# A change to a kernel

A Trainium2 kernel in raw Bass. Each change is traced through the code before it is run; then its result is given, and at the end why.

## The inputs

From the reference program:

~~~python
D_MODEL = 1024
BATCH = 1
SEQ = 1024
DEPTH = 1
CHUNK = 64
N_META = 16
HEAD_DIM = 64
SB_HEADS = 8
SWA_HEADS = 8
SWA_KV_HEADS = 2
SWA_GROUP = SWA_HEADS // SWA_KV_HEADS
SB_WIDTH = SB_HEADS * HEAD_DIM
SWA_WIDTH = SWA_HEADS * HEAD_DIM
SWA_KV_WIDTH = SWA_KV_HEADS * HEAD_DIM
MIX_WIDTH = SB_WIDTH + SWA_WIDTH
IN_WIDTH = 3 * SB_WIDTH + SWA_WIDTH + 2 * SWA_KV_WIDTH
IN_SPLITS = (SB_WIDTH, 2 * SB_WIDTH, 3 * SB_WIDTH, 3 * SB_WIDTH + SWA_WIDTH,
             3 * SB_WIDTH + SWA_WIDTH + SWA_KV_WIDTH)
SB_BLOCK = 128
WINDOW = 128
WINDOW_CHUNKS = WINDOW // CHUNK
ROPE_THETA = 10000.0
PEER_HEADS = 8
PEER_N_KEYS = 128
PEER_N_EXPERTS = PEER_N_KEYS * PEER_N_KEYS
PEER_KEY_DIM = 128
PEER_HALF = PEER_KEY_DIM // 2
PEER_TOPK = 16
PEER_TOKEN_BLOCK = 128
RMS_EPS = 1e-6
kernel_name = 'hybrid_stickbreak_swa_sink_peer_block'
_drawn_inputs = setup_inputs
def setup_inputs(seed: int = 0) -> dict:
    key = jax.random.key(seed)
    ks = jax.random.split(key, 16)
    f32 = jnp.float32
    nrm = lambda k, shape, s: jax.random.normal(k, shape, f32) * s
    return {
        'x': nrm(ks[0], (BATCH, SEQ, D_MODEL), 1.0),
        'meta_tokens': nrm(ks[1], (N_META, D_MODEL), 1.0),
        'ln_mix': 1.0 + nrm(ks[2], (DEPTH, D_MODEL), 0.02),
        'w_in': nrm(ks[3], (DEPTH, D_MODEL, IN_WIDTH), D_MODEL ** -0.5),
        'sb_out_norm': 1.0 + nrm(ks[4], (DEPTH, SB_WIDTH), 0.02),
        'swa_out_norm': 1.0 + nrm(ks[5], (DEPTH, SWA_WIDTH), 0.02),
        'sinks': nrm(ks[6], (DEPTH, SWA_HEADS), 0.5),
        'w_out': nrm(ks[7], (DEPTH, MIX_WIDTH, D_MODEL), MIX_WIDTH ** -0.5),
        'ln_ffn': 1.0 + nrm(ks[8], (DEPTH, D_MODEL), 0.02),
        'peer_query': nrm(ks[9], (DEPTH, D_MODEL, PEER_HEADS * PEER_KEY_DIM), D_MODEL ** -0.5),
        'peer_sub_keys': nrm(ks[10], (DEPTH, PEER_HEADS, 2, PEER_N_KEYS, PEER_HALF), PEER_HALF ** -0.5),
        'expert_u': nrm(ks[11], (DEPTH, PEER_N_EXPERTS, D_MODEL), D_MODEL ** -0.5),
        'expert_v': nrm(ks[12], (DEPTH, PEER_N_EXPERTS, D_MODEL), 0.1),
        'final_norm': 1.0 + nrm(ks[13], (D_MODEL,), 0.02),
    }
def setup_inputs(seed=0):
    import zlib
    import numpy as np
    out = dict(_drawn_inputs(seed))
    spreads = {}
    factors = {'sb_out_norm': 17.387,
     'swa_out_norm': 16.875,
     'sinks': 8.0,
     'ln_ffn': 30.244,
     'final_norm': 7.559}
    for name, (base, spread) in spreads.items():
        noise = np.random.default_rng([zlib.crc32(name.encode()), seed]).standard_normal(out[name].shape)
        drawn = base * np.exp(spread * noise) if base else spread * noise
        out[name] = __import__('jax').numpy.asarray(drawn.astype(out[name].dtype))
    for name, factor in factors.items():
        out[name] = (out[name] * factor).astype(out[name].dtype)
    return out
~~~

## The kernel

This version passes the check below. Parts that the changes do not touch are left out, as marked.

~~~python
from contextlib import ExitStack
import numpy as np
import concourse.bass as bass
from concourse import mybir
F32 = mybir.dt.float32
U32 = mybir.dt.uint32
ALU = mybir.AluOpType
ACT = mybir.ActivationFunctionType
AX = mybir.AxisListType
P = 128
D = 1024
SEQ = 1024
META = 16
HD = 64
HEADS = 8
PAIRS = HEADS // 2
DC = D // P
NT = SEQ // P
L = SEQ + META
QKW = 3 * P
VW = HEADS * HD + P
CHUNK = 64
WIN = META + 3 * CHUNK
PREV = META + CHUNK
KCOLS = META + CHUNK + SEQ
EPS = 1e-6
QSCALE = HD ** -0.5
NKEYS = 128
NEXP = NKEYS * NKEYS
TOPK = 16
PH = 8
K = PH * TOPK
NEG = -1e30
NB = 8
GRP = 2
NG = K // GRP
SEGS = []
_at = 0
for _a0, _na in ((0, 1), (1, 1), (2, 1), (3, 1), (4, 1), (5, 3), (8, 8)):
    _nb = TOPK // (_a0 + 1)
    SEGS.append((_a0, _na, _nb, _at))
    _at += _na * _nb
NC = _at
def units_of(first, end):
    units = []
    for j in list(range(NT - 1, -1, -1)) + [NT]:
        t = max(P * j if j < NT else 0, first)
        while t < end:
            w = min(512 - t % 512, end - t)
            units += [(j, t, w, 0), (j, t, w, 1)]
            t += w
    return units
LAST = PAIRS - 1
EARLY, LATE = units_of(0, 512), units_of(512, SEQ)
LAST_TO = 512 + P
LAST_EARLY, LAST_LATE = units_of(0, LAST_TO), units_of(LAST_TO, SEQ)
assert PAIRS * P == 512 and [u[::3] for u in LATE] == [u[::3] for u in LAST_LATE]
def late_list(b):
    return LAST_LATE if isinstance(b, int) and b == LAST else LATE
SPANS = ((0, 512), (512, 512), (SEQ, META))
KEY_BANKS = (2, 3, 6, 7)
AHEAD = 2
ZB = 4
SPB = 4
assert len(EARLY) % 2 == 0
LATE_AT = [34 + 5 * _u // 4 for _u in range(len(LATE))]
NL = len(LATE)
HEAD_AT = (0, 2, 4, 5, 7, 9, 10)
LKB = 6
NLADD = sum(u[0] < NT for u in LATE)
def adds(units):
    return sum(u[0] < NT for u in units)
def late_units(group):
    return [u for u, at in enumerate(LATE_AT) if at == group]
C_ID, C_TRI, C_ONES, C_M01, C_MNEG, C_PERM = (P * i for i in range(6))
C_IOTA = 6 * P
C_WM = C_IOTA + NC
C_GAIN = C_WM + 2 * WIN
C_LNM = C_GAIN + 8
C_ALL = C_LNM + DC
class Own:
    def __init__(self, engine, semaphore):
        self.engine, self.semaphore, self.n = engine, semaphore, 0
    def link(self, instruction):
        self.n += 1
        instruction.then_inc(self.semaphore, 1)
        self.engine.wait_ge(self.semaphore, self.n)
    def settle(self):
        if self.n:
            self.engine.wait_ge(self.semaphore, self.n)
            self.engine.sem_clear(self.semaphore)
            self.n = 0
def block_program(nc, x, meta, w_pair, w_v, w_kb, consts, rope_cs, w_out, sinks, ln_ffn, fnorm,
                  w_query, keys_t, experts, out):
    with ExitStack() as ctx:
        def sb(name, words):
            return ctx.enter_context(nc.sbuf_tensor(name, [P, words], F32))
        def sem(name):
            return ctx.enter_context(nc.semaphore(name))
        def scratch(name, shape):
            return nc.dram_tensor(name, shape, F32, kind="Internal").ap()
        def parts(region, sizes):
            at, views = 0, []
            for words in sizes:
                views.append(region[:, at:at + words])
                at += words
            return views
        def grid(view, a):
            return view.rearrange("p (a n) -> p a n", a=a)
        ps = ctx.enter_context(nc.psum_tensor("ps", [P, 8, 512], F32))
        cst = sb("cst", C_ALL)
        ident = cst[:, C_ID:C_ID + P]
        negtri = cst[:, C_TRI:C_TRI + P]
        negones = cst[:, C_ONES:C_ONES + P]
        mask01 = cst[:, C_M01:C_M01 + P]
        maskneg = cst[:, C_MNEG:C_MNEG + P]
        perm = cst[:, C_PERM:C_PERM + P]
        iota = cst[:, C_IOTA:C_IOTA + NC]
        winmask = grid(cst[:, C_WM:C_WM + 2 * WIN], 2)
        mixgain = cst[:, C_GAIN:C_GAIN + 8]
        lnmix = cst[:, C_LNM:C_LNM + DC]
        sinkb = sb("sinkb", HEADS)
        lnb = sb("lnb", D)
        fnb = sb("fnb", D)
        keysT = grid(sb("keysT", PH * NKEYS), PH)
        r_uv = sb("r_uv", NB * 2 * D)
        uv = grid(r_uv[:, :], NB)
        xnT_v, vall_v, xt_v = parts(r_uv, [DC * L, (NT + 1) * VW, 2 * D])
        xnT, vall, xt = grid(xnT_v, DC), grid(vall_v, NT + 1), grid(xt_v, 2)
        r_wo = sb("r_wo", DC * D)
        wout = grid(r_wo[:, :], DC)
        wpair_v, wkb_v, xTc_v, vpair_v = parts(r_wo, [DC * QKW, DC * P, 2 * D, (NT + 1) * P])
        wpair, wkb = grid(wpair_v, DC), grid(wkb_v, DC)
        xTc = xTc_v.rearrange("p (u c n) -> p u c n", u=2, c=DC)
        vpair = grid(vpair_v, NT + 1)
        r_wq = sb("r_wq", DC * D)
        wq = grid(r_wq[:, :], DC)
        wv_v, cos, sin = parts(r_wq, [DC * VW, L, L])
        wv = grid(wv_v, DC)
        hncur = sb("hncur", D)
        h2cur = sb("h2cur", D)
        vprev = sb("vprev", P)
        kbcur = sb("kbcur", WIN)
        small = sb("small", 64)
        r_wk = sb("r_wk", 13216)
        (pT_v, ssb_v, sq_v, qT_v, hs, hnn, in_v, topv_v, topi_v, topf_v, cs_v, ci_v,
         lw1_v, tops_v, pos_v, posf_v, idxf, idxn, gn, actv, gel, idxcur, gcur, diag_v) = parts(r_wk, [
             2048, 2048, D, D, D, D, 512 + P + 512, 256, 256, 256, PH * NC, PH * NC,
             512, K, K, K, K, K, K, K, K, K, K, 4 * P])
        pT = pT_v.rearrange("p (a h n) -> p a h n", a=2, h=8)
        s_all = grid(pT_v, 2 * PH)
        ssb = grid(ssb_v[:, 0:HEADS * WIN], HEADS)
        sq = grid(sq_v, 8)
        hnT = grid(sq_v, DC)
        half = TOPK // 2 * NC
        eq_pT, eq_first = (
            [grid(view[:, at:at + half], TOPK // 2) for at in (0, step)]
            for view, step in ((pT_v, PH * NKEYS), (sq_v, half)))
        qT = grid(qT_v, PH)
        ob = grid(qT_v[:, 0:512], 4)
        qb_v, vown, oa_v = parts(in_v, [512, P, 512])
        qb = grid(qb_v, 4)
        oa = grid(oa_v, 4)
        topv, topf = grid(topv_v, 16), grid(topf_v, 16)
        topi = grid(topi_v.bitcast(U32), 16)
        cs, ci = grid(cs_v, PH), grid(ci_v, PH)
        tops, posf = grid(tops_v, PH), grid(posf_v, PH)
        pos = grid(pos_v.bitcast(U32), PH)
        idxf3, gn3, gcur3 = grid(idxf, PH), grid(gn, PH), grid(gcur, PH)
        idxn_u, idxcur_u = idxn.bitcast(U32), idxcur.bitcast(U32)
        diag = grid(diag_v, 4)
        lq, *lkv = parts(in_v, [512] + [2 * P] * 2)
        lkv += parts(sq_v, [2 * P] * (LKB - 2))
        lsp_v, lacc_v = parts(ssb_v, [2 * 512, 2 * 512])
        lsp, lacc = grid(lsp_v, 2), grid(lacc_v, 2)
        laz, lw0_v = parts(qT_v, [512, 512])
        lw = (lw0_v, lw1_v)
        (qpair, kpair, ropx, ropt, az_v, sp_v, w_v2, acc_v, oT) = parts(r_wk, [
            SEQ, L, L, L, 2 * 512, SPB * 512, 2 * 512, 2 * SEQ, SEQ])
        az, sp, wb, acc = grid(az_v, 2), grid(sp_v, SPB), grid(w_v2, 2), grid(acc_v, 2)
        nssq, nr = small[:, 0:2], small[:, 2:4]
        mx, nmx, se, rs, rden = (small[:, 4 + 8 * i:12 + 8 * i] for i in range(5))
        r2 = small[:, 44:46]
        r3 = small[:, 46:48]
        r4 = small[:, 48:50]
        gsum = small[:, 50:58]
        onecol = small[:, 58:59]
        epscol = small[:, 59:60]
        newton = small[:, 60:64]
        qb_dram = scratch("qb_dram", [P, PAIRS, SEQ])
        kb_dram = scratch("kb_dram", [P, KCOLS])
        vb_dram = scratch("vb_dram", [CHUNK + SEQ, P])
        oa_dram = scratch("oa_dram", [P, PAIRS, SEQ])
        lq_dram = scratch("lq_dram", [P, PAIRS, 512])
        lkv_dram = scratch("lkv_dram", [P, PAIRS, NT, 2 * P])
        lkm_dram = scratch("lkm_dram", [P, PAIRS, META])
        lvm_dram = scratch("lvm_dram", [META, PAIRS, P])
        consts_in, side_in, wv_in, wkb_in = sem("consts_in"), sem("side_in"), sem("wv_in"), sem("wkb_in")
# ... lines 199 to 231 left out
        head_ready, head_in, head_exp = sem("head_ready"), sem("head_in"), sem("head_exp")
        rows_in = [sem(f"rows_in{i}") for i in range(NB)]
        idx_ready, dotted, gelu_ready, diag_ready, rows_used = (
            sem("idx_ready"), sem("dotted"), sem("gelu_ready"), sem("diag_ready"), sem("rows_used"))
        h2_copied, h2_free, h3_ready, h3_squared, out_ready, out_done = (
            sem("h2_copied"), sem("h2_free"), sem("h3_ready"), sem("h3_squared"), sem("out_ready"),
            sem("out_done"))
# ... lines 239 to 242 left out
        def gate(eng, name, semaphore, value):
            eng.wait_ge(semaphore, value)
            eng.sem_inc(passed[name], 1)
        N_SIDE = 4
        block = ctx.enter_context(nc.Block())
        @block.sync
        def _(sp_eng):
            e = sp_eng
            e.dma_start(xt[:, 0, :], x[0:P, :]).then_inc(x_in[0], 16)
            e.dma_start(cst[:, :], consts).then_inc(consts_in, 16)
            e.dma_start(xt[:, 1, :], x[P:2 * P, :]).then_inc(x_in[1], 16)
            e.dma_start(wv[:, :, :], w_v).then_inc(wv_in, 16)
            e.dma_start(wkb[:, :, :], w_kb).then_inc(wkb_in, 16)
            e.dma_start(r_wq[:, DC * VW:DC * VW + 2 * L], rope_cs).then_inc(wkb_in, 16)
            e.dma_start(wpair[:, :, :], w_pair[0]).then_inc(wpair_in, 16)
            with nc.sync.Fori(1, NT // 2) as m:
# ... lines 259 to 310 left out
            def load_tile(t):
# ... lines 312 to 315 left out
                e.dma_start(vown[:, :], vb_dram[bass.ds(t * P + CHUNK, P), :]).then_inc(tile_in, 16)
                e.dma_start(hs[:, :], x[cols, :]).then_inc(tile_in, 16)
                if isinstance(t, int) and t == 0:
                    e.wait_ge(oa_out, 16 * PAIRS)
# ... lines 320 to 364 left out
        def _(pool):
# ... lines 366 to 368 left out
            def keep_xT(n, u, rows):
                gate(pool, "pool", xT_ready, n + 1 + AHEAD)
                g.tensor_copy(xnT[:, :, bass.ds(n * P, rows)], xTc[:, u, :, 0:rows]).then_inc(xT_kept, 1)
# ... lines 372 to 405 left out
            def gathers_of(b, late=False):
                for k in range(K):
# ... lines 408 to 413 left out
                    g.indirect_dma_start(uv[:, k % NB, :], None, experts,
                                         bass.IndirectOffsetOnAxis(idxcur_u[:, k:k + 1], 0)
                                         ).then_inc(rows_in[k % NB], 16)
                    if late and k % GRP == GRP - 1:
                        for u in late_units(k // GRP - 6):
# ... lines 419 to 426 left out
        def _(act):
# ... lines 428 to 434 left out
            def log_exp_table():
                act.sem_inc(passed["act"], 1)
                a.preload_act_table_set("natural_log_exp_and_others")
            def rsqrt_mean(r, sums, n):
                log_exp_table()
                link(a.activation(r, sums, ACT.Ln, scale=1.0 / n, bias=epscol[0:r.shape[0], :]))
                return a.activation(r, r, ACT.Exp, scale=-0.5)
            act.wait_ge(eps_set, 1)
            def front(n, u, rows, m):
                act.wait_ge(x_in[u], 16 * m + 16)
                link(a.activation((hncur, h2cur)[u][0:rows, :], xt[0:rows, u, :], ACT.Square,
                                  accum_out=nssq[0:rows, u:u + 1]))
                rsqrt_mean(nr[0:rows, u:u + 1], nssq[0:rows, u:u + 1], D).then_inc(squared, 1)
            def back(n, u, rows):
                act.wait_ge(v_summed, n + 1 + AHEAD)
                a.activation(vall[0:rows, bass.ds(n, 1), 0:512], ps[0:rows, 4 + 2 * u:5 + 2 * u, :], ACT.Copy)
                a.activation(vall[0:rows, bass.ds(n, 1), 512:VW], ps[0:rows, 5 + 2 * u:6 + 2 * u, 0:P], ACT.Copy
                             ).then_inc(v_kept, 1)
# ... lines 453 to 478 left out
                def logs(u):
                    j, t0, w, h = units[u]
                    r = P if j < NT else META
                    act.wait_ge(abs_ready, ub + u + 1)
                    link(a.activation(az[0:r, u % 2, 0:w], az[0:r, u % 2, 0:w], ACT.Exp, scale=-1.0))
                    a.activation(az[0:r, u % 2, 0:w], az[0:r, u % 2, 0:w], ACT.Ln, bias=1.0).then_inc(log_ready, 1)
                def weights(u):
                    j, t0, w, h = units[u]
                    r = P if j < NT else META
                    gate(act, "act", w_used, ub + u + 1)
                    act.wait_ge(tri_done, ub + u + 1)
                    a.activation(wb[0:r, u % 2, 0:w], ps[0:r, u % ZB, 0:w], ACT.Exp).then_inc(w_ready, 1)
# ... lines 491 to 508 left out
            def late_weights(b, u):
                j, t0, w, h = late_list(b)[u]
                r = P if j < NT else META
                if u >= 2:
                    gate(act, "act", lw_used, NL * b + u - 1)
                act.wait_ge(ltri_done, NL * b + u + 1)
                a.activation(lw[u % 2][0:r, 0:w], ps[0:r, 2 + u % ZB, 0:w], ACT.Exp).then_inc(lw_ready, 1)
            def tile_step(step, t):
                if step == "exp":
                    act.wait_ge(max_ready, t + 1)
                    for h in range(HEADS):
                        a.activation(ssb[:, h, :], ssb[:, h, :], ACT.Exp, bias=nmx[:, h:h + 1],
                                     accum_out=rs[:, h:h + 1])
                    a.activation(se, se, ACT.Exp).then_inc(exp_ready, 1)
                elif step == "pT":
                    for i in range(2):
                        act.wait_ge(pt_done, 4 * t + i + 1)
                        last = a.activation(pT[0:PREV, 0, 4 * i:4 * i + 4, :],
                                            grid(ps[0:PREV, 2 + i, :], 4), ACT.Copy)
                    last.then_inc(pt_kept_a, 1)
                elif step == "ob":
                    act.wait_ge(oa_in, 16 * t + 16)
                    a.activation(sq[:, 0:4, :], oa[:, :, :], ACT.Square)
                    act.wait_ge(ob_done, t + 1)
                    a.activation(sq[:, 4:8, :], grid(ps[:, 6, :], 4), ACT.Square)
                    a.activation(ob[:, :, :], grid(ps[:, 6, :], 4), ACT.Copy).then_inc(ob_ready, 1)
                elif step == "h2sq":
                    act.wait_ge(h2_ready, t + 1)
                    link(a.activation(hnn[:, :], hs[:, :], ACT.Square, accum_out=r3[:, 0:1]))
                    rsqrt_mean(r3[:, 1:2], r3[:, 0:1], D).then_inc(h2_squared, 1)
                elif step == "r2":
                    act.wait_ge(ssq_done, t + 1)
                    rsqrt_mean(r2, ps[:, 7, 0:2], HEADS * HD).then_inc(r2_ready, 1)
                elif step == "hnT":
                    for i in range(2):
                        act.wait_ge(hnT_done, 2 * t + i + 1)
                        a.activation(hnT[:, 4 * i:4 * i + 4, :], grid(ps[:, 2 + i, :], 4), ACT.Copy
                                     ).then_inc(hnT_kept, 1)
                elif step == "qT":
                    for i in range(2):
                        act.wait_ge(qT_done, PH * t + 4 * i + 4)
                        a.activation(qT[:, 4 * i:4 * i + 4, :], grid(ps[:, 4 + i, :], 4), ACT.Copy
                                     ).then_inc(qT_kept, 1)
                elif step == "keys":
                    for i, bank in enumerate(KEY_BANKS):
                        act.wait_ge(key_done, 4 * t + i + 1)
                        a.activation(s_all[:, 4 * i:4 * i + 4, :], grid(ps[:, bank, :], 4), ACT.Copy
                                     ).then_inc(key_kept, 1)
                elif step == "gexp":
                    act.wait_ge(gate_in, t + 1)
                    a.activation(gn, gn, ACT.Exp).then_inc(gate_exp, 1)
            def head_gates(h):
                act.wait_ge(head_in, h + 1)
                a.activation(gn3[:, h, :], gn3[:, h, :], ACT.Exp).then_inc(head_exp, 1)
            at = {7: "exp", 10: "pT", 13: "ob", 15: "r2", 20: "h2sq", 23: "hnT", 32: "qT", 34: "keys", 58: "gexp"}
            for step in at.values():
                if step == "gexp":
                    head_gates(0)
                else:
                    tile_step(step, 0)
                if step == "ob":
                    act.wait_ge(wout_in, 16)
                    for c in range(2 * PAIRS):
                        last = a.activation(wout[:, c, :], wout[:, c, :], ACT.Copy, scale=mixgain[:, c:c + 1])
                    last.then_inc(wout_scaled, 1)
            def experts_of(b, more, late=False):
                for n in range(NG):
                    act.wait_ge(dotted, K * b + GRP * (n + 1))
                    a.activation(gel[:, GRP * n:GRP * n + GRP], actv[:, GRP * n:GRP * n + GRP], ACT.Gelu
                                 ).then_inc(gelu_ready, 1)
                    if isinstance(b, int) and b == 0 and n - 1 in HEAD_AT:
                        head_gates(1 + HEAD_AT.index(n - 1))
                    if more and n in at:
                        tile_step(at[n], b + 1)
                    if late and (late_units(n - 4) or late_units(n - 2)):
                        log_exp_table()
                        for u in late_units(n - 4):
                            late_weights(b, u)
                        for u in late_units(n - 2):
                            late_logs(b, u)
                act.wait_ge(h3_ready, b + 1 + 1)
                link(a.activation(hncur[:, :], h2cur[:, :], ACT.Square, accum_out=r4[:, 0:1]))
                rsqrt_mean(r4[:, 1:2], r4[:, 0:1], D).then_inc(h3_squared, 1)
            own.settle()
            experts_of(0, True, True)
# ... lines 594 to 604 left out
        def _(dve):
# ... lines 606 to 615 left out
            v.memset(onecol, 1.0)
            v.memset(epscol, EPS).then_inc(eps_set, 1)
            dve.wait_ge(consts_in, 16)
            def polish(r, sums, n):
                rows, w = r.shape
                m, q = (newton[0:rows, w * i:w * i + w] for i in range(2))
                v.tensor_scalar(m, sums, 1.0 / n, EPS, ALU.mult, ALU.add)
                link(v.tensor_tensor(q, r, r, ALU.mult))
                link(v.tensor_tensor(q, q, m, ALU.mult))
                link(v.tensor_scalar(q, q, -0.5, 1.5, ALU.mult, ALU.add))
                link(v.tensor_tensor(r, r, q, ALU.mult))
            def front(n, u, rows):
                dve.wait_ge(squared, n + 1)
                polish(nr[0:rows, u:u + 1], nssq[0:rows, u:u + 1], D)
                v.tensor_scalar(xt[0:rows, u, :], xt[0:rows, u, :], nr[0:rows, u:u + 1], None, ALU.mult
                                ).then_inc(scaled, 1)
# ... lines 632 to 653 left out
            def rotate(bank, c0, w):
                cols = slice(c0, c0 + w)
                v.tensor_tensor(ropt[:, cols], ps[:, bank, 0:w], sin[:, cols], ALU.mult)
                link(v.tensor_tensor(ropx[:, cols], ropx[:, cols], cos[:, cols], ALU.mult))
                return v.tensor_tensor(ropx[:, cols], ropx[:, cols], ropt[:, cols], ALU.add)
# ... lines 659 to 662 left out
            def pair(hp, units):
# ... lines 664 to 667 left out
                def magnitude(u):
                    j, t0, w, h = units[u]
                    r = P if j < NT else META
                    if u >= 2:
                        dve.wait_ge(sp_ready, ub + u - 1)
                    dve.wait_ge(z_ready, ub + u + 1)
                    v.tensor_scalar(az[0:r, u % 2, 0:w].bitcast(U32), ps[0:r, u % ZB, 0:w].bitcast(U32),
                                    0x7FFFFFFF, None, ALU.bitwise_and).then_inc(abs_ready, 1)
                def softplus(u):
                    j, t0, w, h = units[u]
# ... lines 678 to 702 left out
            def late_softplus(b, u):
# ... lines 704 to 710 left out
                if t0 == P * j:
                    link(i)
                    i = v.tensor_tensor(lsp[:, u % 2, 0:P], lsp[:, u % 2, 0:P], mask01, ALU.mult)
                i.then_inc(lsp_ready, 1)
            def top16(values, places, scores, rows):
# ... lines 716 to 722 left out
                    last = v.match_replace(scores[:, row, :], values[:, row, 0:8], scores[:, row, :], -3e38)
                link(last)
                for row in rows:
                    last = v.max(values[:, row, 8:16], scores[:, row, :])
                link(last)
                for row in rows:
                    last = v.max_index(places[:, row, 8:16], values[:, row, 8:16], scores[:, row, :])
                link(last)
            dve.wait_ge(side_in, 16 * N_SIDE)
            def tile_step(step, t):
                if step == "mask":
                    dve.wait_ge(score_done, t + 1)
                    m = winmask[:, 0 if isinstance(t, int) and t == 0 else 1, :]
                    for i in range(4):
                        last = v.tensor_tensor(ssb[:, 2 * i:2 * i + 2, :], grid(ps[:, 2 + i, 0:2 * WIN], 2),
                                               m.unsqueeze(1).to_broadcast([P, 2, WIN]), ALU.add)
                    link(last)
                    link(v.tensor_reduce(mx, ssb[:, :, :], AX.X, ALU.max))
                    link(v.tensor_tensor(mx, mx, sinkb[:, :], ALU.max))
                    v.tensor_tensor(se, sinkb[:, :], mx, ALU.subtract)
                    v.tensor_scalar(nmx, mx, -1.0, None, ALU.mult).then_inc(max_ready, 1)
                elif step == "norm":
                    dve.wait_ge(exp_ready, t + 1)
                    link(v.tensor_tensor(rden, rs, se, ALU.add))
                    link(v.reciprocal(rden, rden))
                    v.tensor_tensor(ssb[:, :, :], ssb[:, :, :], rden.unsqueeze(2).to_broadcast([P, HEADS, WIN]),
                                    ALU.mult).then_inc(p_ready, 1)
                elif step == "pT":
                    for i in range(2):
                        dve.wait_ge(pt_done, 4 * t + i + 3)
                        last = v.tensor_copy(pT[:, 1, 4 * i:4 * i + 4, :], grid(ps[:, 4 + i, :], 4))
                    last.then_inc(pt_kept_v, 1)
                elif step == "r2":
                    dve.wait_ge(r2_ready, t + 1)
                    polish(r2, ps[:, 7, 0:2], HEADS * HD)
                elif step == "h2":
                    dve.wait_ge(mix_done, 4 * t + 4)
                    hg = grid(hs, 2)
                    link(v.scalar_tensor_tensor(out=hg, in0=ps[:, 2:4, :], scalar=r2[:, 0:1], in1=hg,
                                                op0=ALU.mult, op1=ALU.add))
                    v.scalar_tensor_tensor(out=hg, in0=ps[:, 4:6, :], scalar=r2[:, 1:2], in1=hg,
                                           op0=ALU.mult, op1=ALU.add).then_inc(h2_ready, 1)
                elif step == "hn":
                    dve.wait_ge(h2_squared, t + 1)
                    polish(r3[:, 1:2], r3[:, 0:1], D)
                    v.scalar_tensor_tensor(out=hnn, in0=hs, scalar=r3[:, 1:2], in1=lnb[:, :],
                                           op0=ALU.mult, op1=ALU.mult).then_inc(hn_ready, 1)
                elif step[0] == "cands":
                    heads = slice(4 * step[1], 4 * step[1] + 4)
                    second = slice(PH + 4 * step[1], PH + 4 * step[1] + 4)
                    v.tensor_copy(topf[:, second, :], topi[:, second, :])
                    link(v.tensor_copy(topf[:, heads, :], topi[:, heads, :]))
                    link(v.tensor_scalar(topf[:, heads, :], topf[:, heads, :], float(NKEYS), None, ALU.mult))
                    for both, into in ((topv, cs), (topf, ci)):
                        for a0, na, nb, at in SEGS:
                            last = v.tensor_tensor(
                                into[:, heads, at:at + na * nb].rearrange("p h (a b) -> p h a b", a=na),
                                both[:, heads, a0:a0 + na].unsqueeze(3).to_broadcast([P, 4, na, nb]),
                                both[:, second, 0:nb].unsqueeze(2).to_broadcast([P, 4, na, nb]), ALU.add)
                    link(last)
                elif step == "gate":
                    v.tensor_tensor(gn3, tops[:, :, :], tops[:, :, 0:1].to_broadcast([P, PH, TOPK]),
                                    ALU.subtract).then_inc(gate_in, 1)
                    link(v.tensor_copy(idxn_u, idxf))
                elif step == "routed":
                    dve.wait_ge(gate_exp, t + 1)
                    link(v.tensor_reduce(gsum, gn3, AX.X, ALU.add))
                    link(v.reciprocal(gsum, gsum))
                    v.tensor_tensor(gn3, gn3, gsum.unsqueeze(2).to_broadcast([P, PH, TOPK]), ALU.mult
                                    ).then_inc(routed, 1)
                    v.tensor_copy(idxcur_u[:, 0:K // 2], idxn_u[:, 0:K // 2]).then_inc(idx_ready, 1)
                elif step[0] == "top":
                    if step[1] == 0:
                        gate(dve, "dve", key_kept, 4 * t + 4)
                    top16(topv, topi, s_all, (step[1], PH + step[1]))
                elif step[0] == "pick":
                    h = step[1]
                    eq = eq_first if isinstance(t, int) and t == 0 else eq_pT
                    top16(tops, pos, cs, (h,))
                    link(v.tensor_copy(posf[:, h, :], pos[:, h, :]))
                    for k in range(TOPK):
                        last = v.scalar_tensor_tensor(out=eq[2 * k // TOPK][:, k % (TOPK // 2), :], in0=iota, scalar=posf[:, h, k:k + 1],
                                                      in1=ci[:, h, :], op0=ALU.is_equal, op1=ALU.mult,
                                                      accum_out=idxf3[:, h, k:k + 1])
                    link(last)
            at = {6: "mask", 8: "norm", 11: "pT", 16: "r2", 19: "h2", 21: "hn", 40: ("cands", 0),
                  49: ("cands", 1), 57: "gate", 59: "routed"}
            for h in range(4):
                at.update({36 + h: ("top", h), 41 + 2 * h: ("pick", h), 42 + 2 * h: ("top", 4 + h),
                           50 + 2 * h: ("pick", 4 + h)})
            def head_experts(h):
                tile_step(("pick", h), 0)
                v.tensor_copy(idxcur_u[:, TOPK * h:TOPK * h + TOPK], idxf3[:, h, :]).then_inc(head_ready, 1)
                v.tensor_tensor(gn3[:, h, :], tops[:, h, :], tops[:, h, 0:1].to_broadcast([P, TOPK]),
                                ALU.subtract).then_inc(head_in, 1)
            def head_gates(h):
                dve.wait_ge(head_exp, h + 1)
                link(v.tensor_reduce(gsum[:, h:h + 1], gn3[:, h, :], AX.X, ALU.add))
                link(v.reciprocal(gsum[:, h:h + 1], gsum[:, h:h + 1]))
                link(v.tensor_scalar(gcur3[:, h, :], gn3[:, h, :], gsum[:, h:h + 1], None, ALU.mult))
            for n in sorted(at):
                if at[n] == ("pick", 0):
                    head_experts(0)
                elif at[n][0] != "pick" and at[n] not in ("gate", "routed"):
                    tile_step(at[n], 0)
            link(v.tensor_copy(hncur[:, :], hnn))
            head_gates(0)
            def experts_of(b, more, late=False):
                first = isinstance(b, int) and b == 0
                if not first:
                    v.tensor_copy(idxcur_u[:, K // 2:K], idxn_u[:, K // 2:K]).then_inc(idx_ready, 1)
                    v.tensor_copy(hncur[:, :], hnn)
                    dve.wait_ge(routed, b + 1 + 1)
                    link(v.tensor_copy(gcur, gn))
                for n in range(NG + 1):
                    if n < NG:
                        for k in range(GRP * n, GRP * n + GRP):
                            dve.wait_ge(rows_in[k % NB], (16 * K // NB) * b + 16 * (k // NB + 1))
                            v.tensor_tensor_reduce(uv[:, k % NB, 0:D], uv[:, k % NB, 0:D], hncur[:, :], 1.0, 0.0,
                                                   ALU.mult, ALU.add, actv[:, k:k + 1]).then_inc(dotted, 1)
                    if n == 2:
                        dve.wait_ge(h2_free, b + 1)
                        v.tensor_copy(h2cur[:, :], hs).then_inc(h2_copied, 1)
                    if n > 0:
                        m = n - 1
                        dve.wait_ge(rows_used, K * b + GRP * m + GRP - 4 + NB)
                        dve.wait_ge(gelu_ready, NG * b + m + 1)
                        for k in range(GRP * m, GRP * m + GRP):
                            v.tensor_scalar(diag[:, k % 4, :], ident, gel[:, k:k + 1], gcur[:, k:k + 1],
                                            ALU.mult, ALU.mult).then_inc(diag_ready, 1)
                    if late:
                        for u in late_units(n - 3):
                            late_softplus(b, u)
                        if n == LATE_AT[-1] + 6:
                            dve.wait_ge(lw_used, NL * b + NL)
                            c = late_list(b)[-1][1] - 512
                            v.tensor_copy(laz[:, c:512], ps[:, 6, c:512]).then_inc(lo_ready, 1)
                    if first and n in HEAD_AT:
                        head_experts(1 + HEAD_AT.index(n))
                    if first and n - 2 in HEAD_AT:
                        head_gates(1 + HEAD_AT.index(n - 2))
                    if more and n in at:
                        tile_step(at[n], b + 1)
                dve.wait_ge(rows_used, K * b + K + NB)
                hg = h2cur[:, :].rearrange("p (a n) -> p a n", a=2)
                v.tensor_tensor(hg, ps[:, 0:2, :], hg, ALU.add).then_inc(h3_ready, 1)
                dve.wait_ge(h3_squared, b + 1)
                polish(r4[:, 1:2], r4[:, 0:1], D)
                v.scalar_tensor_tensor(out=h2cur[:, :], in0=h2cur[:, :], scalar=r4[:, 1:2], in1=fnb[:, :],
                                       op0=ALU.mult, op1=ALU.mult).then_inc(out_ready, 1)
            own.settle()
            experts_of(0, True, True)
# ... lines 875 to 885 left out
        def _(pe):
# ... lines 887 to 891 left out
            def front(n, u, rows):
                pe.wait_ge(xT_ready, n + 1)
                pe.wait_ge(scaled, n + 1)
                for c in range(DC):
                    last = t_.transpose(ps[:, 2 * u + c // 4, P * (c % 4):P * (c % 4) + rows],
                                        xt[0:rows, u, P * c:P * c + P], ident[0:rows, 0:rows])
                last.then_inc(turned, 1)
            def back(n, u, rows):
                pe.wait_ge(v_kept, n + 1)
                pe.wait_ge(xT_ready, n + 1 + AHEAD)
                for bank, c0, w in ((4 + 2 * u, 0, 512), (5 + 2 * u, 512, P)):
                    for c in range(DC):
                        last = t_.matmul(ps[0:rows, bank, 0:w], xTc[:, u, c, 0:rows], wv[:, c, c0:c0 + w],
                                         start=c == 0, stop=c == DC - 1)
                last.then_inc(v_summed, 1)
# ... lines 907 to 948 left out
                def scores(u):
                    j, t0, w, h = units[u]
                    r = P if j < NT else META
                    rows = slice(HD * h, HD * h + HD)
                    gate(pe, "pe", w_ready, ub + (u + 1 if u >= ZB else ZB))
                    t_.matmul(ps[0:r, u % ZB, 0:w], kpair[rows, P * j:P * j + r], qpair[rows, t0:t0 + w],
                              start=True, stop=False, skip_group_check=True).then_inc(z_ready, 1)
# ... lines 956 to 973 left out
                def weigh(u):
                    j, t0, w, h = units[u]
                    r = P if j < NT else META
                    first = not any(x[3] == h and x[1] // 512 == t0 // 512 for x in units[:u])
                    gate(pe, "pe", w_ready, ub + u + 1 + ZB)
                    t_.matmul(ps[HD * h:HD * h + HD, 6 + t0 // 512, t0 % 512:t0 % 512 + w],
                              vpair[0:r, j, HD * h:HD * h + HD], wb[0:r, u % 2, 0:w], start=first,
                              stop=j == NT, skip_group_check=True).then_inc(w_used, 1)
# ... lines 982 to 1027 left out
            def late_weigh(b, u):
                j, t0, w, h = late_list(b)[u]
                i, r, c = NT - 1 - j if j < NT else NT, (P if j < NT else META), t0 - 512
                gate(pe, "pe", lw_ready, NL * b + u + 1)
                t_.matmul(ps[HD * h:HD * h + HD, 6, c:c + w], lkv[i % LKB][0:r, P + HD * h:P + HD * h + HD],
                          lw[u % 2][0:r, 0:w], start=u < 2, stop=j == NT, skip_group_check=True
                          ).then_inc(lw_used, 1)
            pe.wait_ge(side_in, 16 * N_SIDE)
            def tile_step(step, t):
# ... lines 1037 to 1077 left out
                elif step == "hnT":
                    pe.wait_ge(hn_ready, t + 1)
                    for c in range(DC):
                        last = t_.transpose(ps[:, 2 + c // 4, P * (c % 4):P * (c % 4) + P], hnn[:, P * c:P * c + P],
                                            ident)
                        if c % 4 == 3:
                            last.then_inc(hnT_done, 1)
                elif step[0] == "query":
                    h = step[1]
                    if h == 0:
                        pe.wait_ge(wq_in, 16)
                        pe.wait_ge(hnT_kept, 2 * t + 2)
                    for c in range(DC):
                        last = t_.matmul(ps[:, 4 + h // 4, P * (h % 4):P * (h % 4) + P], wq[:, c, P * h:P * h + P],
                                         hnT[:, c, :], start=c == 0, stop=c == DC - 1)
                    last.then_inc(qT_done, 1)
                elif step == "keys":
# ... lines 1095 to 1099 left out
                                             keysT[rows, 4 * (i % 2) + h, :], start=True, stop=True)
                        last.then_inc(key_done, 1)
            at = {4: "scores", 9: "pT", 12: "pv", 13: "ssq", 22: "hnT", 33: "keys"}
            at.update({14 + i: ("mix", i) for i in range(4)})
            at.update({24 + i: ("query", i) for i in range(PH)})
            for n in sorted(at):
                tile_step(at[n], 0)
            def experts_of(b, more, late=False):
                for n in range(NG):
                    for k in range(GRP * n, GRP * n + GRP):
                        if k == 0:
                            pe.wait_ge(h3_ready, b + 1)
                        pe.wait_ge(diag_ready, K * b + k + 1)
                        for i in range(2):
                            last = t_.matmul(ps[:, i, :], diag[:, k % 4, :],
                                             uv[:, k % NB, D + 512 * i:D + 512 * i + 512], start=k == 0,
                                             stop=k == K - 1)
                        last.then_inc(rows_used, 1)
                    if more and n in at:
                        tile_step(at[n], b + 1)
                    if late:
                        for u in late_units(n - 2):
                            late_later(b, u)
                        for u in late_units(n - 4):
                            late_weigh(b, u)
                        for u in late_units(n):
                            late_scores(b, u)
# ... lines 1127 to 1132 left out
def constants():
    f = np.float32
    s, t = np.arange(P)[:, None], np.arange(P)[None, :]
    c = np.zeros((P, C_ALL), f)
    c[:, C_ID:C_ID + P] = s == t
    c[:, C_TRI:C_TRI + P] = -(s >= t).astype(f)
    c[:, C_ONES:C_ONES + P] = -1
    c[:, C_M01:C_M01 + P] = s < t
    c[:, C_MNEG:C_MNEG + P] = np.where(s < t, 0, NEG)
    c[:, C_PERM:C_PERM + P] = s == (t // HD) * HD + (t + HD // 2) % HD
    c[:, C_IOTA:C_IOTA + NC] = np.arange(NC)
    part = np.concatenate([[0] * META, [1] * CHUNK, [2] * CHUNK, [3] * CHUNK])[None, :]
    chunk = s // CHUNK
    seen = (part == 0) | (part == 1 + chunk) | (part == 2 + chunk)
    c[:, C_WM:C_WM + WIN] = np.where(seen & (part != 1), 0, NEG)
    c[:, C_WM + WIN:C_WM + 2 * WIN] = np.where(seen, 0, NEG)
    return c
def rope_table():
    f = np.float32
    half = HD // 2
    freq = f(10000.0) ** (-np.arange(half, dtype=f) / f(half))
    position = np.concatenate([np.arange(META, L), np.arange(META)]).astype(f)
    angle = (position[None, :] * np.tile(freq, P // half)[:, None]).astype(f)
    sign = np.where(np.arange(P) % HD < half, f(-1), f(1))[:, None]
    return np.concatenate([np.cos(angle), sign * np.sin(angle)], axis=1).astype(f)
def kernel(x, meta_tokens, ln_mix, w_in, sb_out_norm, swa_out_norm, sinks, w_out, ln_ffn, peer_query,
           peer_sub_keys, expert_u, expert_v, final_norm):
    from concourse import bacc
    from concourse.bass_utils import run_bass_kernel_spmd
    def rows(w):
        return w.reshape(-1, P, w.shape[-1]).transpose(1, 0, 2)
    w_in, w_out = np.asarray(w_in)[0], np.asarray(w_out)[0]
    width = HEADS * HD
    order = np.arange(width).reshape(2, PAIRS, HD).transpose(1, 0, 2).reshape(-1)
    qa, ka, va, qb, kb, vb = np.split(w_in, [width, 2 * width, 3 * width, 4 * width, 4 * width + P], axis=1)
    qb = qb[:, order]
    w_pair = np.stack([rows(np.concatenate([m[:, P * i:P * i + P] for m in (qa, ka, qb)], axis=1))
                       for i in range(PAIRS)])
    w_out = np.concatenate([w_out[:width], w_out[width:][order]])
    gains = np.concatenate([np.asarray(sb_out_norm)[0], np.asarray(swa_out_norm)[0][order]])
    consts = constants()
    consts[:, C_GAIN:C_GAIN + 8] = gains.reshape(8, P).T
    consts[:, C_LNM:C_LNM + DC] = np.asarray(ln_mix)[0].reshape(DC, P).T
    keys_t = np.asarray(peer_sub_keys)[0].transpose(1, 3, 0, 2).reshape(P, PH, NKEYS)
    given = [
        ("x", np.asarray(x)[0]), ("meta", np.asarray(meta_tokens)), ("w_pair", w_pair),
        ("w_v", rows(np.concatenate([va, vb], axis=1))), ("w_kb", rows(kb)), ("consts", consts),
        ("rope_cs", rope_table()), ("w_out", rows(w_out)), ("sinks", np.asarray(sinks)[0]),
        ("ln_ffn", np.asarray(ln_ffn)[0]), ("fnorm", np.asarray(final_norm)),
# ... lines 1182 to 1186 left out
    for name, array in given:
        arrays["in_" + name] = np.ascontiguousarray(array)
        args.append(nc.dram_tensor("in_" + name, array.shape, F32, kind="ExternalInput").ap())
    out = nc.dram_tensor("result", (SEQ, D), F32, kind="ExternalOutput").ap()
# ... lines 1191 to 1194 left out
~~~

## The check

Each version is built for the chip and then run in the instruction-level simulator with its race detector on. The run must end, and the outputs must be finite and agree with the reference within bounds. A version can fail by a data race, a semaphore race, a deadlock, NaN or inf, wrong values, a read of memory that it has not written, or a refusal by the build. The simulator fills memory that was never written with NaN and refuses most reads of bytes that still belong to an earlier tile.

## Change 1, to the kernel above

~~~diff
--- before.py
+++ after.py
@@ -33,6 +33,7 @@
 NEG = -1e30
 NB = 8
 GRP = 2
+HALF = P // GRP
 NG = K // GRP
 SEGS = []
 _at = 0
@@ -77,7 +78,8 @@
 C_WM = C_IOTA + NC
 C_GAIN = C_WM + 2 * WIN
 C_LNM = C_GAIN + 8
-C_ALL = C_LNM + DC
+C_ID64 = C_LNM + DC
+C_ALL = C_ID64 + HALF
 class Own:
     def __init__(self, engine, semaphore):
         self.engine, self.semaphore, self.n = engine, semaphore, 0
@@ -119,6 +121,7 @@
         winmask = grid(cst[:, C_WM:C_WM + 2 * WIN], 2)
         mixgain = cst[:, C_GAIN:C_GAIN + 8]
         lnmix = cst[:, C_LNM:C_LNM + DC]
+        ident64 = cst[:, C_ID64:C_ID64 + HALF]
         sinkb = sb("sinkb", HEADS)
         lnb = sb("lnb", D)
         fnb = sb("fnb", D)
@@ -137,16 +140,17 @@
         wq = grid(r_wq[:, :], DC)
         wv_v, cos, sin = parts(r_wq, [DC * VW, L, L])
         wv = grid(wv_v, DC)
-        hncur = sb("hncur", D)
+        hnrep_v = sb("hnrep", GRP * D)
+        hnrep, hncur = grid(hnrep_v[:, :], GRP), hnrep_v[:, 0:D]
         h2cur = sb("h2cur", D)
         vprev = sb("vprev", P)
         kbcur = sb("kbcur", WIN)
         small = sb("small", 64)
-        r_wk = sb("r_wk", 13216)
-        (pT_v, ssb_v, sq_v, qT_v, hs, hnn, in_v, topv_v, topi_v, topf_v, cs_v, ci_v,
-         lw1_v, tops_v, pos_v, posf_v, idxf, idxn, gn, actv, gel, idxcur, gcur, diag_v) = parts(r_wk, [
-             2048, 2048, D, D, D, D, 512 + P + 512, 256, 256, 256, PH * NC, PH * NC,
-             512, K, K, K, K, K, K, K, K, K, K, 4 * P])
+        r_wk = sb("r_wk", 12576)
+        (pT_v, ssb_v, sq_v, qT_v, hs, hnn, in_v, topv_v, topf_v, cs_v, ci_v,
+         lw1_v, tops_v, posf_v, idxf, gn, actv, idxcur, gcur, diag_v) = parts(r_wk, [
+             2048, 2048, D, D, D, D, 512 + P + 512, 256, 256, PH * NC, PH * NC,
+             512, K, K, K, K, K, K, K, NB * HALF])
         pT = pT_v.rearrange("p (a h n) -> p a h n", a=2, h=8)
         s_all = grid(pT_v, 2 * PH)
         ssb = grid(ssb_v[:, 0:HEADS * WIN], HEADS)
@@ -162,13 +166,13 @@
         qb = grid(qb_v, 4)
         oa = grid(oa_v, 4)
         topv, topf = grid(topv_v, 16), grid(topf_v, 16)
-        topi = grid(topi_v.bitcast(U32), 16)
+        topi = grid(topf_v.bitcast(U32), 16)
         cs, ci = grid(cs_v, PH), grid(ci_v, PH)
         tops, posf = grid(tops_v, PH), grid(posf_v, PH)
-        pos = grid(pos_v.bitcast(U32), PH)
+        pos = grid(posf_v.bitcast(U32), PH)
         idxf3, gn3, gcur3 = grid(idxf, PH), grid(gn, PH), grid(gcur, PH)
-        idxn_u, idxcur_u = idxn.bitcast(U32), idxcur.bitcast(U32)
-        diag = grid(diag_v, 4)
+        idxcur_u = idxcur.bitcast(U32)
+        diag = grid(diag_v, NB)
         lq, *lkv = parts(in_v, [512] + [2 * P] * 2)
         lkv += parts(sq_v, [2 * P] * (LKB - 2))
         lsp_v, lacc_v = parts(ssb_v, [2 * 512, 2 * 512])
@@ -574,7 +578,7 @@
             def experts_of(b, more, late=False):
                 for n in range(NG):
                     act.wait_ge(dotted, K * b + GRP * (n + 1))
-                    a.activation(gel[:, GRP * n:GRP * n + GRP], actv[:, GRP * n:GRP * n + GRP], ACT.Gelu
+                    a.activation(actv[:, GRP * n:GRP * n + GRP], actv[:, GRP * n:GRP * n + GRP], ACT.Gelu
                                  ).then_inc(gelu_ready, 1)
                     if isinstance(b, int) and b == 0 and n - 1 in HEAD_AT:
                         head_gates(1 + HEAD_AT.index(n - 1))
@@ -729,6 +733,18 @@
                     last = v.max_index(places[:, row, 8:16], values[:, row, 8:16], scores[:, row, :])
                 link(last)
             dve.wait_ge(side_in, 16 * N_SIDE)
+            def spread(into, of, n0, n1):
+                for q in range(GRP):
+                    for j in range(GRP):
+                        last = v.tensor_copy(
+                            into[HALF * q:HALF * q + HALF, n0:n1].rearrange("p (m j) -> p m j", j=GRP)[:, :, j],
+                            of[HALF * j:HALF * j + HALF, n0:n1].rearrange("p (m q) -> p m q", q=GRP)[:, :, q])
+                return last
+            def repeat_rows():
+                for q in range(GRP):
+                    for j in range(GRP):
+                        last = v.tensor_copy(hnrep[HALF * q:HALF * q + HALF, j, :], hnn[HALF * j:HALF * j + HALF, :])
+                return last
             def tile_step(step, t):
                 if step == "mask":
                     dve.wait_ge(score_done, t + 1)
@@ -783,14 +799,13 @@
                 elif step == "gate":
                     v.tensor_tensor(gn3, tops[:, :, :], tops[:, :, 0:1].to_broadcast([P, PH, TOPK]),
                                     ALU.subtract).then_inc(gate_in, 1)
-                    link(v.tensor_copy(idxn_u, idxf))
                 elif step == "routed":
                     dve.wait_ge(gate_exp, t + 1)
                     link(v.tensor_reduce(gsum, gn3, AX.X, ALU.add))
                     link(v.reciprocal(gsum, gsum))
                     v.tensor_tensor(gn3, gn3, gsum.unsqueeze(2).to_broadcast([P, PH, TOPK]), ALU.mult
                                     ).then_inc(routed, 1)
-                    v.tensor_copy(idxcur_u[:, 0:K // 2], idxn_u[:, 0:K // 2]).then_inc(idx_ready, 1)
+                    spread(idxcur_u, idxf, 0, K // 2).then_inc(idx_ready, 1)
                 elif step[0] == "top":
                     if step[1] == 0:
                         gate(dve, "dve", key_kept, 4 * t + 4)
@@ -812,43 +827,44 @@
                            50 + 2 * h: ("pick", 4 + h)})
             def head_experts(h):
                 tile_step(("pick", h), 0)
-                v.tensor_copy(idxcur_u[:, TOPK * h:TOPK * h + TOPK], idxf3[:, h, :]).then_inc(head_ready, 1)
+                spread(idxcur_u, idxf, TOPK * h, TOPK * h + TOPK).then_inc(head_ready, 1)
                 v.tensor_tensor(gn3[:, h, :], tops[:, h, :], tops[:, h, 0:1].to_broadcast([P, TOPK]),
                                 ALU.subtract).then_inc(head_in, 1)
             def head_gates(h):
                 dve.wait_ge(head_exp, h + 1)
                 link(v.tensor_reduce(gsum[:, h:h + 1], gn3[:, h, :], AX.X, ALU.add))
                 link(v.reciprocal(gsum[:, h:h + 1], gsum[:, h:h + 1]))
-                link(v.tensor_scalar(gcur3[:, h, :], gn3[:, h, :], gsum[:, h:h + 1], None, ALU.mult))
+                link(v.tensor_scalar(gn3[:, h, :], gn3[:, h, :], gsum[:, h:h + 1], None, ALU.mult))
+                link(spread(gcur, gn, TOPK * h, TOPK * h + TOPK))
             for n in sorted(at):
                 if at[n] == ("pick", 0):
                     head_experts(0)
                 elif at[n][0] != "pick" and at[n] not in ("gate", "routed"):
                     tile_step(at[n], 0)
-            link(v.tensor_copy(hncur[:, :], hnn))
+            link(repeat_rows())
             head_gates(0)
             def experts_of(b, more, late=False):
                 first = isinstance(b, int) and b == 0
                 if not first:
-                    v.tensor_copy(idxcur_u[:, K // 2:K], idxn_u[:, K // 2:K]).then_inc(idx_ready, 1)
-                    v.tensor_copy(hncur[:, :], hnn)
+                    spread(idxcur_u, idxf, K // 2, K).then_inc(idx_ready, 1)
+                    repeat_rows()
                     dve.wait_ge(routed, b + 1 + 1)
-                    link(v.tensor_copy(gcur, gn))
+                    link(spread(gcur, gn, 0, K))
                 for n in range(NG + 1):
                     if n < NG:
                         for k in range(GRP * n, GRP * n + GRP):
                             dve.wait_ge(rows_in[k % NB], (16 * K // NB) * b + 16 * (k // NB + 1))
-                            v.tensor_tensor_reduce(uv[:, k % NB, 0:D], uv[:, k % NB, 0:D], hncur[:, :], 1.0, 0.0,
+                            v.tensor_tensor_reduce(uv[:, k % NB, 0:D], uv[:, k % NB, 0:D], hnrep[:, k % GRP, :], 1.0, 0.0,
                                                    ALU.mult, ALU.add, actv[:, k:k + 1]).then_inc(dotted, 1)
                     if n == 2:
                         dve.wait_ge(h2_free, b + 1)
                         v.tensor_copy(h2cur[:, :], hs).then_inc(h2_copied, 1)
                     if n > 0:
                         m = n - 1
-                        dve.wait_ge(rows_used, K * b + GRP * m + GRP - 4 + NB)
+                        dve.wait_ge(rows_used, K * b + GRP * m + GRP)
                         dve.wait_ge(gelu_ready, NG * b + m + 1)
                         for k in range(GRP * m, GRP * m + GRP):
-                            v.tensor_scalar(diag[:, k % 4, :], ident, gel[:, k:k + 1], gcur[:, k:k + 1],
+                            v.tensor_scalar(diag[:, k % NB, :], ident64, actv[:, k:k + 1], gcur[:, k:k + 1],
                                             ALU.mult, ALU.mult).then_inc(diag_ready, 1)
                     if late:
                         for u in late_units(n - 3):
@@ -1106,15 +1122,17 @@
                 tile_step(at[n], 0)
             def experts_of(b, more, late=False):
                 for n in range(NG):
-                    for k in range(GRP * n, GRP * n + GRP):
-                        if k == 0:
-                            pe.wait_ge(h3_ready, b + 1)
-                        pe.wait_ge(diag_ready, K * b + k + 1)
-                        for i in range(2):
-                            last = t_.matmul(ps[:, i, :], diag[:, k % 4, :],
-                                             uv[:, k % NB, D + 512 * i:D + 512 * i + 512], start=k == 0,
-                                             stop=k == K - 1)
-                        last.then_inc(rows_used, 1)
+                    if n == 0:
+                        pe.wait_ge(h3_ready, b + 1)
+                    pe.wait_ge(diag_ready, K * b + GRP * n + GRP)
+                    for i in range(2):
+                        for j in range(GRP):
+                            k = GRP * n + j
+                            last = t_.matmul(ps[HALF * j:HALF * j + HALF, i, :], diag[:, k % NB, :],
+                                             uv[:, k % NB, D + 512 * i:D + 512 * i + 512], start=n == 0,
+                                             stop=n == NG - 1)
+                            if i == 1:
+                                last.then_inc(rows_used, 1)
                     if more and n in at:
                         tile_step(at[n], b + 1)
                     if late:
@@ -1141,6 +1159,7 @@
     c[:, C_MNEG:C_MNEG + P] = np.where(s < t, 0, NEG)
     c[:, C_PERM:C_PERM + P] = s == (t // HD) * HD + (t + HD // 2) % HD
     c[:, C_IOTA:C_IOTA + NC] = np.arange(NC)
+    c[:, C_ID64:C_ID64 + HALF] = s % HALF == np.arange(HALF)[None, :]
     part = np.concatenate([[0] * META, [1] * CHUNK, [2] * CHUNK, [3] * CHUNK])[None, :]
     chunk = s // CHUNK
     seen = (part == 0) | (part == 1 + chunk) | (part == 2 + chunk)
~~~

### Trace

1. The diff, hunk by hunk.
   - `HALF = P // GRP` = 64.
   - `C_ID64` adds 64 columns to `cst`, named `ident64`.
   - `hncur` becomes the first D columns of `hnrep` (2·D words).
   - `r_wk` shrinks to 12576. `topi_v`, `pos_v`, `idxn` and `gel` go; `diag` becomes 8 slots of 64.
   - `topi` aliases `topf`, and `pos` aliases `posf`.
   - ACT's Gelu works in place on `actv`.
   - `spread` and `repeat_rows` are new DVE copies across partition halves.
   - `routed`, `head_experts`, `head_gates` and `experts_of` use them; `idxn`'s copy in `gate` is gone.
   - DVE's `rows_used` wait changes from `GRP - 4 + NB` to `GRP`.
   - PE issues four matmuls of M=64 per group, into banks 0 and 1.
   - `constants()` fills `C_ID64`.

2. Constants. `s % HALF == np.arange(HALF)[None, :]` has shape [128, 64], the slice's shape. `consts` is loaded whole by the DMA on `consts_in`, for which DVE waits at its start. `ident64` is written before its first read.

3. `r_wk` by hand. NC = 16+8+5+4+3+6+8 = 50. Sizes: 4096 + 4096 + 1152 = 9344; +512 = 9856; +800 = 10656; +512 = 11168; seven K = 896 gives 12064; 8·64 = 512 gives 12576. This equals the declaration, and the twenty names match twenty sizes. The pair-phase view takes 1024 + 3·1040 + 1024 + 2048 + 1024 + 2048 + 1024 = 11312 words, which fits.

4. SBUF total in words: cst 1250+64 = 1314; sinkb 8; lnb, fnb and keysT 3072; r_uv 16384; r_wo and r_wq 16384; hnrep 2048; h2cur 1024; vprev 128; kbcur 208; small 64; r_wk 12576. The sum is 53210 words, 212840 bytes. The Trainium skill's SBUF page gives about 208 KiB usable after the 16 KiB DMA scratch, which is 212992 bytes. 152 bytes remain. Rounding `cst` (5256 bytes) up to 32 costs 24 and to 64 costs 56, plus 32 for `sinkb`; both still fit. Only a coarser rounding such as 128 (120 + 96 + 64 = 280) would overflow, and nothing printed shows one. Lines 199 to 231 are left out; the surrounding lines declare semaphores. Tight, but it fits on the printed sum.

5. Moved views against the pair phase. `oT` sits at 10288..11312. It formerly overlapped `cs`, `ci` and `lw1`; now it overlaps `ci`, `lw1`, `tops` (11168..11296) and `posf` (11296..11424). Could DVE write `tops` while `oT` is still being stored? `load_tile(0)` waits `oa_out, 16 * PAIRS` before what follows; ACT's "ob" waits `oa_in`, "r2" follows it, and DVE's "h2" at 19 follows `r2_ready`. `pick` comes after step 40. `lw1` is written by ACT only in the late groups, later still. Bodies of `load_tile` and `pair` are partly left out, but the new overlaps come later in the chain than the old ones. `diag` at 12064 lies past 11312.

6. Does the routing still mean the same? `spread` writes `into[64q+i, 2m+j] = of[64j+i, 2m+q]`. For m=0, j=1, q=0: partition i, column 1 holds token 64+i's expert 0. `repeat_rows` puts token 64j+i's `hnn` in `hnrep[64q+i, j]`, and the dot uses `hnrep[:, k % GRP, :]`, with k % 2 = j. `gcur` is spread the same way. `diag[64q+i, c]` is nonzero only at i = c. The matmul contracts 128 partitions and puts the sum over q into `ps[64j+c, i, :]`, token 64j+c. Over n = 0..63 each token meets experts 2n and 2n+1: all 128. Head slices of 16 columns are whole pairs, so no spread crosses a head.

7. Index conversion. `spread(idxcur_u, idxf, ...)` copies fp32 to uint32, the conversion the old `head_experts` made. `head_experts(0)` reads `idxf` after `link(last)` in pick, and `head_ready` rises once, with the fourth copy on DVE's strict FIFO. For block b+1, `idxf[K/2:K]` is read at its start; `idxf` is next written by pick at n=41. Dropping `idxn` therefore loses no value. First-half columns are written at n=59, past pick's last step 56, when DVE has consumed rows up to k=117 or more and gathers no longer need k<64. `gathers_of` is partly left out; the increments it can wait for keep their counts.

8. In-place aliases. `v.tensor_copy(topf[:, second, :], topi[:, second, :])` reads and writes the same word per element, so neither port order nor pipelining mixes elements. `cands 0` touches rows 0..3 and 8..11; later `top` steps write rows 4..7 and 12..15. After conversion nobody needs the integers. The next tile's `top` at 36 follows the linked reads. `pos` to `posf` has the same shape, per head, after top16's link.

9. `actv` in place. ACT waits `dotted`, rewrites two columns and increments `gelu_ready`; DVE waits `NG*b+m+1` and reads `actv`. The next block's dot writes the same column after DVE has seen that wait. Other columns are other bytes. No race follows.

10. `hncur` as ACT's sink. The Square into `hncur` now overwrites `hnrep[:, 0, :]`. ACT waits `h3_ready`, issued by DVE after the last dot; DVE waits `h3_squared` before the next `repeat_rows`. Both directions are ordered. `hnn` is rewritten by h2sq at n=20 after `h2_ready`, which follows the linked spread behind `repeat_rows`.

11. `diag` slots. At b=0, m=0 the wait is 2, against an initial allowance of NB=8. At m=4 slots 0 and 1 are reused by k=8,9: the wait is 10 = 8 + 2, so k=0,1 have been used. At m=63 it is 128 = 8 + 120, covering k=118,119, whose slots 6 and 7 are rewritten by 126,127. The next block continues since K % 8 = 0. The increments preceding the allowance are in left-out lines; the old waits also began below 8, at 6.

12. PE order and deadlock. PE waits `K*b + 2n + 2`; DVE makes both diagonals before needing anything from group n. Increments come at i=1 for j=0 and then j=1, each after that slot's i=0 read; the tensor page states that MATMULs complete in program order. The final `K*b + K + NB` is unchanged.

13. PSUM flags. At n=0 four starts occur: bank 0 and bank 1, partitions 0..63 and 64..127. Does j=1's start clear j=0's bits? The Trainium skill's PSUM page confines the zero region to the bank and the quadrants written: quadrants 0,1 against 2,3. They are independent, and later accumulations stand. Column tile 64 with K=128, M=64 is legal. These calls lack `skip_group_check`, which `weigh` passes for two halves of a bank; each group here has one start, one stop and a fixed region, so nothing printed shows a conflict.

14. Cross-half copies have one SBUF input each, starting at partition 0 or 64 over 64 partitions, so the two-input quadrant hazard does not arise. `head_gates` links the normalisation before `spread` reads `gn` and links the spread; head 1's gate runs at n=2, far before m=8.

15. Weighing. No fault has been found. The riskiest new access is the pair of half-bank accumulation groups, closed by the quadrant-wise zero region; the thinnest margin is SBUF, 152 bytes by sum. The forecast is that the version passes, with a build refusal as the main remaining possibility.

Verdict before the run: it passes the check (chance of passing: 82 in 100).

### Result

The version was refused by the build.

~~~text
AssertionError: ran out of SBUF while allocating tensor r_wk (dt.float32[128, 12576]); need 50304B, have 50272B (base=179072, top=229344)
  line 1210, in kernel: block_program(nc, *args, out)
  line 149, in block_program: r_wk = sb("r_wk", 12576)
  line 99, in sb: return ctx.enter_context(nc.sbuf_tensor(name, [P, words], F32))
~~~

## Trying a fix

The message says that `r_wk`, 12576 words or 50304 bytes, starts at base=179072 and has 50272 bytes up to top=229344: 32 too few. The tensors before it sum to 40634 words, 162536 bytes; with the 16384-byte scratch that is 178920. The real base is 152 higher, and the top is 32 below 224 KiB, so step 4's margin of 152 becomes -32. The change set it off: +64 words in `cst`, +1024 for `hnrep`, only -640 in `r_wk`. A repair within `r_wk` needs eight words or more, preferably beyond any rounding. `posf_v` offers 128. Head h's positions can use row h of `topf`: `("cands", 0)` finishes with rows 0 to 3 before picks 0 to 3, and `("cands", 1)` with rows 4 to 7 before picks 4 to 7.

~~~diff
--- before.py
+++ after.py
@@ -147,9 +147,9 @@
         kbcur = sb("kbcur", WIN)
         small = sb("small", 64)
-        r_wk = sb("r_wk", 12576)
+        r_wk = sb("r_wk", 12448)
         (pT_v, ssb_v, sq_v, qT_v, hs, hnn, in_v, topv_v, topf_v, cs_v, ci_v,
-         lw1_v, tops_v, posf_v, idxf, gn, actv, idxcur, gcur, diag_v) = parts(r_wk, [
+         lw1_v, tops_v, idxf, gn, actv, idxcur, gcur, diag_v) = parts(r_wk, [
              2048, 2048, D, D, D, D, 512 + P + 512, 256, 256, PH * NC, PH * NC,
-             512, K, K, K, K, K, K, K, NB * HALF])
+             512, K, K, K, K, K, K, NB * HALF])
         pT = pT_v.rearrange("p (a h n) -> p a h n", a=2, h=8)
         s_all = grid(pT_v, 2 * PH)
@@ -169,6 +169,6 @@
         topi = grid(topf_v.bitcast(U32), 16)
         cs, ci = grid(cs_v, PH), grid(ci_v, PH)
-        tops, posf = grid(tops_v, PH), grid(posf_v, PH)
-        pos = grid(posf_v.bitcast(U32), PH)
+        tops, posf = grid(tops_v, PH), grid(topf_v[:, 0:K], PH)
+        pos = grid(topf_v[:, 0:K].bitcast(U32), PH)
         idxf3, gn3, gcur3 = grid(idxf, PH), grid(gn, PH), grid(gcur, PH)
         idxcur_u = idxcur.bitcast(U32)
~~~

`r_wk` now needs 12448 words, 49792 bytes, leaving 480 of 50272. The views sum to 12448, past the pair phase's 11312. Picks 0 to 3 may run between `top` steps 4 to 7, but those touch other rows; the next tile's `top` follows every pick. `idxf` now overlaps 16 words of `oT`, written in the same pick as `tops`, which already overlapped it. The main risk is a fault hidden by the refusal, such as the half-bank matmul groups. Chance of passing: 77 in 100.

The patched version passed the check.

The pass confirms that the build accepts `r_wk` at 12448 words and that the checker accepts row h of `topf` for head h's positions; it tests neither alone, nor how the 152 bytes arise. The last reads of `oT` are in left-out lines, so that its overlap with `idxf` is harmless rests on the pass of the check. The patched version was not run on a chip. It cures the fault for the check and keeps the whole change. It gives up separate storage, so each pick must follow its `cands` step, as it already did. Rows 8 to 15 would also serve.

## Why change 1 failed

The rule comes from the allocator's refusal: a tensor must fit between the current base and the top, wherever an approximate budget puts the limit. The Trainium skill's SBUF page gives only "≈208 KiB usable"; here 184 bytes of it, rounding or small reservations, were not available to the tensors.

What protected these lines before was slack. The change adds 256 bytes for `ident64` and 4096 for the wider `hnrep`, and takes back 2560 from `r_wk`, a net growth of 1792. The passing kernel had 1760 bytes spare.

On a chip. The build refuses this version, so no program exists and nothing reaches a chip.

The trace in hindsight. Step 4 went wrong: "152 bytes remain" and "Tight, but it fits on the printed sum". The sum of 53210 words, 212840 bytes, is right. The budget of 212992 is not, and so "both still fit", said of rounding to 32 or 64, is false too: the step treats the page's "≈208 KiB" as an exact bound, with nothing else reserved.

The step even computed how padding eats the margin, then let an unverified 152 bytes out of about 208 KiB stand as a fit. The printed code accounts for the tensors summed up to `r_wk`, and the page's "≈" shows that the bound is loose; so small a margin against it proves nothing. Before the build, nothing printed gave the exact base and top; the message gives both.

"Only a coarser rounding such as 128" would overflow is false. The build overflowed although the base lies just 152 bytes above the plain sum with the scratch, less than the 280 of that rounding. The message does not settle whether rounding to 32 or 64, or some reservation, makes up the 152.

Step 15 named a build refusal as the main remaining possibility, yet still forecast a pass. The half-bank accumulation groups that it called the riskiest new access stayed in the patched version, which passed.

To carry over. When a change grows SBUF tensors and the summed total lands within a few hundred bytes of the roughly 208 KiB budget, the fit is unproven: alignment and small reservations must be counted as well. Here 184 bytes of them exceeded a 152-byte margin.
